# A change to a kernel

A Trainium2 kernel in Tile for eight cores. Each change is traced through the code before it is run; then its result is given, and at the end why.

## The inputs

From the reference program:

~~~python
D_MODEL = 1024
BATCH = 1
SEQ = 1024
DEPTH = 1
CHUNK = 64
CONV_WIDTH = 512
CONV_GROUPS = 8
CONV_TAPS = 3
N_HEADS = 8
HEAD_DIM = 64
ATTN_WIDTH = N_HEADS * HEAD_DIM
D_FF = 4 * D_MODEL
Q_BLOCK = 128
N_MOD = 6
EPS = 1e-6
IN_COLS = 3 * CONV_WIDTH + 3 * ATTN_WIDTH + 2 * D_MODEL
kernel_name = "hybrid_shortconv_stickbreaking_block"
_drawn_inputs = setup_float32
def setup_float32(seed: int = 0) -> dict:
    key = jax.random.key(0)
    ks = jax.random.split(key, 16)
    f32 = jnp.float32
    L, D = DEPTH, D_MODEL
    def nrm(k, shape, fan_in):
        return jax.random.normal(k, shape, f32) * (fan_in ** -0.5)
    def gain(k):
        return 1.0 + 0.05 * jax.random.normal(k, (L, D), f32)
    return {
        "x": jax.random.normal(ks[0], (BATCH, SEQ, D), f32),
        "c": jax.random.normal(ks[1], (BATCH, D), f32),
        "w_ada": nrm(ks[2], (L, D, N_MOD * D), D) * 0.5,
        "b_ada": 0.01 * jax.random.normal(ks[3], (L, N_MOD * D), f32),
        "g_pre_mix": gain(ks[4]),
        "g_post_mix": gain(ks[5]),
        "g_pre_mlp": gain(ks[6]),
        "g_post_mlp": gain(ks[7]),
        "w_in": nrm(ks[8], (L, D, IN_COLS), D),
        "conv_w": nrm(ks[9], (L, CONV_TAPS, CONV_WIDTH), CONV_TAPS),
        "w_proj_conv": nrm(ks[10], (L, CONV_WIDTH, D), CONV_WIDTH),
        "w_proj_attn": nrm(ks[11], (L, ATTN_WIDTH, D), ATTN_WIDTH),
        "w_out": nrm(ks[12], (L, D, D), D),
        "w_mlp_in": nrm(ks[13], (L, D, D_FF), D),
        "w_mlp_out": nrm(ks[14], (L, D_FF, D), D_FF),
    }
def setup_float32(seed=0):
    import zlib
    import numpy as np
    out = dict(_drawn_inputs(seed))
    spreads = {}
    factors = {'b_ada': 3.55, 'g_post_mlp': 2.777}
    for name, (base, spread) in spreads.items():
        noise = np.random.default_rng([zlib.crc32(name.encode()), seed]).standard_normal(out[name].shape)
        drawn = base * np.exp(spread * noise) if base else spread * noise
        out[name] = __import__('jax').numpy.asarray(drawn.astype(out[name].dtype))
    for name, factor in factors.items():
        out[name] = (out[name] * factor).astype(out[name].dtype)
    return out
def setup_inputs():
    return {k: jnp.asarray(v).astype(jnp.bfloat16) for k, v in setup_float32(0).items()}
~~~

## The kernel

This version passes the check below.

~~~python
from contextlib import ExitStack
from concourse import mybir, bass
import concourse.tile as tile
from concourse.libnrt import PhysicalAddress, get_dma_mask_from_physical, logical_to_physical_core_id
ACT = mybir.ActivationFunctionType
ALU = mybir.AluOpType
AX = mybir.AxisListType
BF = mybir.dt.bfloat16
F32 = mybir.dt.float32
ET = mybir.EngineType
G8 = [list(range(8))]
SH = ("core_a", "core_b", "hbm")
EPS = 1e-6
NEG = 30000.0
def input_shard_spec():
    return {
        "x": (None, SH, None),
        "w_ada": (None, SH, None),
        "c": (None, SH),
        "conv_w": (None, None, SH),
        "w_mlp_in": (None, None, "hbm"),
        "w_mlp_out": (None, "hbm", None),
    }
def kernel(tc, ins, outs):
    nc = tc.nc
    x_in = ins["x"][0]
    out = outs[0][0]
    es = ExitStack()
    with es:
        sb = es.enter_context(tc.sbuf_pool(name="sb", bufs=1))
        ps = es.enter_context(tc.psum_pool(name="ps", bufs=1))
        es1 = ExitStack()
        s1 = es1.enter_context(tc.sbuf_pool(name="s1", bufs=1))
        es.enter_context(tc.manual_schedule(engines={ET.PE, ET.Activation, ET.DVE, ET.Pool, ET.SP}))
        def mm_tile(name):
            return ps.tile([128, 512], F32, name=name, tag="mm", bufs=2)
        def zz_tile(name):
            return ps.tile([128, 512], F32, name=name, tag="zz", bufs=4)
        def tp_tile(name):
            return ps.tile([128, 8, 128], BF, name=name, tag="tp", bufs=1)
        def acc_tile(name):
            return ps.tile([128, 512], F32, name=name, tag="acc", bufs=1)
        def small(name, n=1, dt=F32):
            return sb.tile([128, n], dt, name=name)
        def slot(m):
            return 2 * (m % 4) + m // 4
        xr = s1.tile([128, 1024], BF, name="xr")
        nc.sync.dma_start(out=xr[:], in_=x_in)
        wada = s1.tile([128, 6144], BF, name="wada")
        wa_in = ins["w_ada"][0]
        cT = small("cT", 1, BF)
        nc.scalar.dma_start(out=cT[:], in_=ins["c"][:, :].rearrange("b p -> p b"))
        nc.scalar.dma_start(out=wada[:, 1024:2048], in_=wa_in[:, 1024:2048])
        w_in = ins["w_in"][0]
        wraw = s1.tile([128, 8, 640], BF, name="wraw")
        gates = []
        def wcol(s):
            d = nc.sync.dma_start(out=wraw[:, :, 64 * s:64 * s + 64], in_=w_in[:, bass.ds(pid * 64 + 512 * s, 64)].rearrange("(k p) n -> p k n", p=128))
            while gates:
                after(d, gates.pop(), "gate")
        pid = nc.sync.partition_id()
        wcol(3)
        wcol(2)
        epst = small("epst")
        nc.gpsimd.memset(epst[:], EPS)
        dsq = small("dsq")
        nc.scalar.activation(dsq[:], epst[:], ACT.Sqrt)
        ones = small("ones", 128, BF)
        nc.gpsimd.memset(ones[:], 1.0)
        cst = sb.tile([128, 512], BF, name="cst")
        ident = cst[:, 0:128]
        ntri = cst[:, 128:256]
        nones = cst[:, 256:384]
        maskb = cst[:, 384:512]
        nc.gpsimd.affine_select(ident, ones[:], [[-1, 128]], ALU.is_equal, 0.0, base=0, channel_multiplier=1)
        nc.gpsimd.memset(nones, -1.0)
        nc.gpsimd.affine_select(ntri, nones, [[-1, 128]], ALU.is_ge, 0.0, base=0, channel_multiplier=1)
        nc.gpsimd.memset(maskb, -NEG)
        nc.gpsimd.affine_select(maskb, maskb, [[-1, 128]], ALU.is_ge, 0.0, base=0, channel_multiplier=1)
        prm = s1.tile([128, 128], BF, name="prm")
        nc.vector.memset(prm[:], 0.0)
        prm2 = s1.tile([128, 128], BF, name="prm2")
        nc.vector.memset(prm2[:], 0.0)
        nc.sync.dma_start(out=prm[0:48, :], in_=ins["b_ada"][0].rearrange("(j p) -> j p", p=128))
        nc.sync.dma_start(out=prm[48:56, :], in_=ins["g_pre_mix"][0].rearrange("(j p) -> j p", p=128))
        wcol(4)
        nc.sync.dma_start(out=prm2[0:8, :], in_=ins["g_pre_mlp"][0].rearrange("(j p) -> j p", p=128))
        wcol(5)
        chain = []
        depth = [4]
        def hold():
            gates.append(nc.gpsimd.nop())
        def after(d, inst, why):
            tc.add_manual_dep(d.ins, inst.ins.name, mybir.DependencyInfo(mybir.DependencyClass.Sync, mybir.DependencyReason.DATA), reason=why)
        def bulk(dst, src):
            d = nc.sync.dma_start(out=dst, in_=src)
            while gates:
                after(d, gates.pop(), "gate")
            if len(chain) >= depth[0]:
                after(d, chain[-depth[0]], "throttle")
            chain.append(d)
        zcol = small("zcol", 128, BF)
        nc.vector.memset(zcol[:], 0.0)
        onesm = small("onesm", 128, BF)
        nc.gpsimd.memset(onesm[:], 1.0 / 128.0)
        eps2 = small("eps2")
        nc.gpsimd.memset(eps2[:], EPS * EPS)
        mgA = sb.tile([128, 9, 8], F32, name="mgA")
        mgS = sb.tile([128, 9, 8], F32, name="mgS")
        mgB = sb.tile([128, 8, 32], F32, name="mgB")
        HK = [(0, 1), (1, 1), (2, 1), (3, 1), (4, 2), (6, 2)]
        hTq = [s1.tile([128, 8, n, 128], BF, name="hT%d" % k0) for k0, n in HK]
        def hk(k):
            i = max(i for i, (k0, n) in enumerate(HK) if k0 <= k)
            return hTq[i], k - HK[i][0]
        tG = [sb.tile([128, 8, 2, 64], BF, name="tG%d" % w) for w in range(2)]
        Ec = sb.tile([64, 8, 128], BF, name="Ec")
        Ea = sb.tile([64, 8, 128], BF, name="Ea")
        junk = s1.tile([128, 1024], BF, name="junk")
        ssh = small("ssh", 2)
        sse = small("sse")
        rsx = small("rsx")
        nc.scalar.activation(junk[:, 0:512], xr[:, 0:512], ACT.Square, scale=1.0 / 32.0, accum_out=ssh[:, 0:1])
        nc.vector.scalar_tensor_tensor(junk[:, 512:1024], xr[:, 512:1024], 1.0 / 1024.0, xr[:, 512:1024], ALU.mult, ALU.mult, accum_out=ssh[:, 1:2])
        nc.vector.tensor_scalar(sse[:], ssh[:, 1:2], EPS, None, ALU.add)
        nc.scalar.activation(rsx[:], ssh[:, 0:1], ACT.Sqrt, bias=sse[:])
        nc.vector.reciprocal(rsx[:], rsx[:])
        mpA = mm_tile("mpA")
        msA = small("msA", 16)
        dg = small("dg", 128, BF)
        def keep_warm(n, w=512):
            warm = acc_tile("warm")
            for _ in range(n):
                if w <= 128:
                    nc.tensor.matmul(warm[:, 0:w], lhsT=zcol[:], rhs=zcol[:, 0:w], start=True, stop=True)
                else:
                    nc.tensor.matmul(warm[:, 0:w], lhsT=ident, rhs=cst[:, 0:w], start=True, stop=True)
        keep_warm(22, 128)
        xrp = ps.tile([128, 8, 128], BF, name="xrp", tag="zz", bufs=4)
        xrT = sb.tile([128, 8, 128], BF, name="xrT")
        for k in range(8):
            nc.tensor.transpose(xrp[:, slot(k), :], xr[:, k * 128:(k + 1) * 128], ident)
        for j in range(8, 16):
            nc.tensor.matmul(mpA[:, j:j + 1], lhsT=wada[:, j * 128:(j + 1) * 128], rhs=cT[:], start=True, stop=True)
        nc.vector.tensor_scalar(dg[:], ident, rsx[:], None, ALU.mult)
        nc.vector.tensor_copy(msA[:, 8:16], mpA[:, 8:16])
        keep_warm(3, 128)
        xp = [zz_tile("xp") for _ in range(2)]
        xT = s1.tile([128, 8, 128], BF, name="xT")
        for k in range(8):
            nc.tensor.matmul(xp[k // 4][:, (k % 4) * 128:(k % 4 + 1) * 128], lhsT=xr[:, k * 128:(k + 1) * 128], rhs=dg[:], start=True, stop=True)
        def xevac(k0, n, eng):
            dst = xT[:, k0:k0 + n, :].rearrange("p k t -> p (k t)")
            src = xp[k0 // 4][:, (k0 % 4) * 128:(k0 % 4 + n) * 128]
            eng(dst, src)
        xevac(0, 1, nc.vector.tensor_copy)
        xevac(1, 1, nc.scalar.copy)
        xevac(2, 2, nc.vector.tensor_copy)
        xevac(4, 4, nc.scalar.copy)
        nc.scalar.copy(xrT[:], xrp[:])
        prmT_ps = mm_tile("prmT_ps")
        nc.tensor.matmul(prmT_ps[:, 0:128], lhsT=prm[:], rhs=ident, start=True, stop=True)
        prmT = small("prmT", 128)
        nc.vector.tensor_copy(prmT[:], prmT_ps[:, 0:128])
        nc.vector.tensor_scalar(mgA[:, 8, :], prmT_ps[:, 8:16], 1.0, None, ALU.add)
        nc.vector.tensor_copy(mgS[:, 8, :], prmT_ps[:, 0:8])
        cs = ExitStack()
        cc = cs.enter_context(tc.collective(replica_groups=G8, shared_outs=[mgA[:, 0:8, :], mgS[:, 0:8, :]] + [t[:] for t in hTq] + [mgB[:], tG[0][:], tG[1][:], Ec[:], Ea[:]], sems=12))
        sA, sB, sAt, sGA, sGB, sS = cc.sems[:6]
        sC = sB
        sX = cc.sems[6:12]
        iA = cc.remote_dma_broadcast_einops(mgA[:, 0:8, :], msA[:, 8:16], remote_sem=sA, repeat="R p f -> S p R f")
        iX = []
        def xsend(i):
            k0, n = HK[i]
            iX.append(cc.remote_dma_broadcast_einops(hTq[i][:].rearrange("p r k t -> p r (k t)"), xT[:, k0:k0 + n, :].rearrange("p k t -> p (k t)"), remote_sem=sX[i], repeat="R p f -> S p R f"))
        xsend(0)
        xsend(1)
        hold()
        wsh = nc.sync.dma_start(out=wada[:, 0:1024], in_=wa_in[:, 0:1024])
        after(wsh, gates.pop(), "gate")
        for i in range(2, 5):
            xsend(i)
        cc.wait_inc(sA, iA, acquire=[mgA[:, 0:8, :]])
        keep_warm(8)
        def mod_sum(mg, lo, n, nm):
            md = small("md" + nm, n)
            nc.vector.tensor_reduce(md[:], mg[:].rearrange("p r j -> p j r"), axis=AX.X, op=ALU.add)
            nc.vector.tensor_tensor(md[:], md[:], prmT[:, lo:lo + n], ALU.add)
            return md
        md1 = small("md1", 8)
        nc.vector.tensor_reduce(md1[:], mgA[:].rearrange("p r j -> p j r"), axis=AX.X, op=ALU.add)
        gs1 = small("gs1", 8)
        nc.vector.tensor_tensor(gs1[:], md1[:], prmT[:, 48:56], ALU.mult)
        sh1 = small("sh1", 8, BF)
        mdS = small("mdS", 8)
        for i in range(3):
            cc.wait_inc(sX[i], iX[i], acquire=[hTq[i][:]])
        def shift_send():
            mpS = acc_tile("mpS")
            for j in range(8):
                nc.tensor.matmul(mpS[:, j:j + 1], lhsT=wada[:, j * 128:(j + 1) * 128], rhs=cT[:], start=True, stop=True)
            nc.vector.tensor_copy(msA[:, 0:8], mpS[:, 0:8])
            iS = cc.remote_dma_broadcast_einops(mgS[:, 0:8, :], msA[:, 0:8], remote_sem=sS, repeat="R p f -> S p R f")
            xsend(5)
            hold()
            for i in range(3, 5):
                cc.wait_inc(sX[i], iX[i], acquire=[hTq[i][:]])
            cc.wait_inc(sS, iS, acquire=[mgS[:, 0:8, :]])
            cc.wait_inc(sX[5], iX[5], acquire=[hTq[5][:]])
            nc.vector.tensor_reduce(mdS[:], mgS[:].rearrange("p r j -> p j r"), axis=AX.X, op=ALU.add)
            nc.vector.tensor_copy(sh1[:], mdS[:])
            late_loads()
        wt = s1.tile([128, 8, 640], BF, name="wt")
        def wscale(k, lo, hi, act=False, pool=False):
            if act:
                nc.scalar.activation(wt[:, k, lo:hi], wraw[:, k, lo:hi], ACT.Copy, scale=gs1[:, k:k + 1])
            elif pool:
                nc.gpsimd.tensor_scalar(wt[:, k, lo:hi], wraw[:, k, lo:hi], gs1[:, k:k + 1], None, ALU.mult)
            else:
                nc.vector.tensor_scalar(wt[:, k, lo:hi], wraw[:, k, lo:hi], gs1[:, k:k + 1], None, ALU.mult)
        wscale(0, 128, 256)
        wscale(1, 128, 256)
        wscale(0, 256, 384, act=True)
        wscale(1, 256, 384, act=True)
        for k in range(2, 8):
            wscale(k, 128, 384, act=(k % 4 == 2))
        dsp = small("dsp")
        nc.scalar.activation(dsp[:], epst[:], ACT.Softplus)
        wpc = sb.tile([128, 4, 1024], BF, name="wpc")
        wpa = sb.tile([128, 4, 1024], BF, name="wpa")
        wo = sb.tile([128, 8, 1024], BF, name="wo")
        w1 = ins["w_mlp_in"][0]
        w2 = ins["w_mlp_out"][0]
        NG = 4
        wis, wos = [], []
        loads = []
        def load_group(g, pool, bufs):
            a = pool.tile([128, 8, 512], BF, name="wi", tag="w8", bufs=bufs)
            b = pool.tile([128, 4, 1024], BF, name="wmo", tag="w8", bufs=bufs)
            wis.append(a)
            wos.append(b)
            for h in range(4):
                bulk(a[:, 2 * h:2 * h + 2, :], w1[256 * h:256 * (h + 1), g * 512:(g + 1) * 512].rearrange("(k p) n -> p k n", p=128))
                yield
            for h in range(4):
                bulk(b[:, h:h + 1, :], w2[g * 512 + 128 * h:g * 512 + 128 * (h + 1), :].rearrange("(k p) n -> p k n", p=128))
                yield
        def load(n):
            for _ in range(n):
                while loads and next(loads[0], "end") == "end":
                    loads.pop(0)
        def late_loads():
            wcol(0)
            wcol(1)
            nc.sync.dma_start(out=prm2[8:16, :], in_=ins["g_post_mix"][0].rearrange("(j p) -> j p", p=128))
            nc.sync.dma_start(out=prm2[16:24, :], in_=ins["g_post_mlp"][0].rearrange("(j p) -> j p", p=128))
            for i in range(2):
                nc.sync.dma_start(out=prm2[32:35, 64 * i:64 * i + 64], in_=ins["conv_w"][0])
            nc.sync.dma_start(out=wraw[:, :, 384:640], in_=w_in[:, bass.ds(pid * 256 + 3072, 256)].rearrange("(k p) n -> p k n", p=128))
            for q in range(4):
                bulk(wada[:, 2048 + 1024 * q:3072 + 1024 * q], wa_in[:, 2048 + 1024 * q:3072 + 1024 * q])
            for dst, nm in ((wpc, "w_proj_conv"), (wpa, "w_proj_attn")):
                for h in range(4):
                    bulk(dst[:, h:h + 1, :], ins[nm][0][128 * h:128 * (h + 1), :].rearrange("(s p) n -> p s n", p=128))
            for h, n in [(0, 1), (1, 1), (2, 1), (3, 1), (4, 1), (5, 1), (6, 2)]:
                bulk(wo[:, h:h + n, :], ins["w_out"][0][128 * h:128 * (h + n), :].rearrange("(k p) n -> p k n", p=128))
            loads.extend([load_group(0, sb, 4), load_group(1, sb, 4)])
            load(6)
        bias = small("bias", 5)
        bq = small("bq")
        bg = small("bg", 2)
        def biasmm(gs):
            pb = acc_tile("pb")
            for g in gs:
                for k in range(8):
                    nc.tensor.matmul(pb[:, g:g + 1], lhsT=wraw[:, k, g * 128:(g + 1) * 128], rhs=sh1[:, k:k + 1], start=(k == 0), stop=(k == 7))
            for lo, hi in ((0, 1), (1, 3), (3, 5)):
                if lo in gs:
                    nc.vector.tensor_copy(bias[:, lo:hi], pb[:, lo:hi])
        def hx(k, c):
            t, i = hk(k)
            return t[:, 4 * c:4 * c + 4, i, :]
        def proj(p, g, c, ks):
            for k in ks:
                nc.tensor.matmul(p[:], lhsT=wt[:, k, g * 128:(g + 1) * 128], rhs=hx(k, c), start=(k == 0), stop=(k == 7))
        qT = s1.tile([128, 1024], BF, name="qT")
        nc.gpsimd.memset(qT[64:128, :], 0.0)
        kvT = s1.tile([128, 1024], BF, name="kvT")
        vN = s1.tile([128, 8, 128], BF, name="vN")
        nc.gpsimd.memset(vN[:, :, 64:128], 0.0)
        bS = s1.tile([128, 512], BF, name="bS")
        uS = s1.tile([128, 1024], BF, name="uS")
        vc = s1.tile([128, 514], BF, name="vc")
        nc.vector.memset(vc[0:64, 0:2], 0.0)
        H = [slice(0, 512), slice(512, 1024)]
        p1 = [None, None]
        p2 = [None, None]
        for c in range(2):
            mk = zz_tile if c == 0 else mm_tile
            p1[c], p2[c] = mk("p1"), mk("p2")
        for k in range(4):
            for c in range(2):
                proj(p1[c], 1, c, [k])
            for c in range(2):
                proj(p2[c], 2, c, [k])
            if k == 2:
                shift_send()
        for k in range(8):
            wscale(k, 0, 128, pool=True)
        for k in range(8):
            wscale(k, 384, 640, pool=True)
        def u_evac(c):
            nc.vector.tensor_scalar(uS[64:128, H[c]], p1[c][0:64, :], bias[0:64, 1:2], None, ALU.add)
        def kv_evac(c):
            nc.vector.tensor_scalar(kvT[:, H[c]], p2[c][:], bias[:, 2:3], None, ALU.add)
        for c in range(2):
            proj(p1[c], 1, c, range(4, 6))
            proj(p2[c], 2, c, range(4, 6))
        biasmm([1, 2])
        nc.vector.tensor_scalar(bq[:], bias[:, 1:2], 0.125, None, ALU.mult)
        for c in range(2):
            proj(p1[c], 1, c, range(6, 8))
            nc.scalar.activation(qT[0:64, H[c]], p1[c][64:128, :], ACT.Identity, bias=bq[64:128, :], scale=0.125)
            proj(p2[c], 2, c, range(6, 8))
            kv_evac(c)
            if c == 0:
                u_evac(0)
        prmT2_ps = tp_tile("prmT2_ps")
        nc.tensor.transpose(prmT2_ps[:, 0, :], prm2[:], ident)
        prmT2 = small("prmT2", 128)
        oC = s1.tile([64, 1024], BF, name="oC")
        tg = [sb.tile([128, 8, 2, 64], BF, name="tg%d" % w) for w in range(2)]
        msB = small("msB", 32)
        incs = {}
        tanhs = []
        phase = {"exp": False}
        def vN_make(c):
            vp = tp_tile("vp")
            for t in range(4 * c, 4 * c + 4):
                nc.tensor.transpose(vp[:, t, :], kvT[:, t * 128:(t + 1) * 128], ident)
            ts = slice(4 * c, 4 * c + 4)
            nc.vector.tensor_copy(vN[:, ts, 0:64], vp[:, ts, 64:128])
        mpBt = []
        mpj = list(range(32))
        def modb_mm(n):
            if not mpBt:
                mpBt.append(ps.tile([128, 512], F32, name="mpB", tag="tp", bufs=1))
            for _ in range(n):
                j = mpj.pop(0)
                nc.tensor.matmul(mpBt[0][:, j:j + 1], lhsT=wada[:, (16 + j) * 128:(17 + j) * 128], rhs=cT[:], start=True, stop=True)
        def f_modb():
            nc.vector.tensor_copy(msB[:], mpBt[0][:, 0:32])
            incs["B"] = cc.remote_dma_broadcast_einops(mgB[:], msB[:], remote_sem=sB, repeat="R p f -> S p R f")
            cc.wait_inc(sB, incs["B"] + incs["C"], acquire=[Ec[:], mgB[:]])
        p0 = [None, None]
        def f_p0(c, n):
            def run():
                if n == 0:
                    p0[c] = mm_tile("p0")
                proj(p0[c], 0, c, range(2 * n, 2 * n + 2))
            return run
        def p0_evac(c):
            P = slice(64 * c, 64 * c + 64)
            nc.vector.scalar_tensor_tensor(vc[P, 2:514], p0[c][64:128, :], bias[64:128, 0:1], uS[64:128, H[c]], ALU.add, ALU.mult)
            nc.vector.tensor_scalar(bS[P, :], p0[c][0:64, :], bias[0:64, 0:1], None, ALU.add)
        def conv_taps():
            nc.vector.tensor_copy(vc[64:128, 0:2], vc[0:64, 512:514])
            ya = s1.tile([128, 512], BF, name="ya")
            yb = s1.tile([128, 512], BF, name="yb")
            nc.vector.tensor_scalar(ya[:], vc[:, 2:514], prmT2[:, 34:35], None, ALU.mult)
            nc.vector.scalar_tensor_tensor(yb[:], vc[:, 1:513], prmT2[:, 33:34], ya[:], ALU.mult, ALU.add)
            nc.vector.scalar_tensor_tensor(ya[:], vc[:, 0:512], prmT2[:, 32:33], yb[:], ALU.mult, ALU.add)
            for c in range(2):
                P = slice(64 * c, 64 * c + 64)
                nc.vector.tensor_tensor(oC[:, H[c]], ya[P, :], bS[P, :], ALU.mult)
            incs["C"] = cc.remote_dma_broadcast_einops(Ec[:], oC[:].rearrange("p (s f) -> p s f", s=8), remote_sem=sC, rearrange="R p S f -> S p R f")
        def f_wg():
            biasmm([0, 3, 4])
            nc.vector.tensor_scalar(bg[:], bias[:, 3:5], 0.5, None, ALU.mult)
        pgs = {}
        def f_pg(w, j, n):
            def run():
                if n == 0:
                    pgs[w, j] = mm_tile("pg")
                for k in range(2 * n, 2 * n + 2):
                    t, i = hk(k)
                    nc.tensor.matmul(pgs[w, j][:], lhsT=wt[:, k, 384 + 128 * j:512 + 128 * j], rhs=t[:, :, i, 64 * w:64 * w + 64], start=(k == 0), stop=(k == 7))
                if n == 3:
                    tanhs.append((w, j))
                    if phase["exp"]:
                        flush_tanh()
            return run
        def flush_tanh():
            while tanhs:
                w, j = tanhs.pop(0)
                nc.scalar.activation(tg[w][:, :, j, :], pgs[w, j][:].rearrange("p (s t) -> p s t", s=8), ACT.Tanh, bias=bg[:, j:j + 1], scale=0.5)
        def gates_send(w):
            return cc.remote_dma_broadcast_einops(tG[w][:].rearrange("p r j t -> p r (j t)"), tg[w][:].rearrange("p s j t -> p s (j t)"), remote_sem=(sGA, sGB)[w], rearrange="R p S f -> S p R f")
        mods = []
        gs2 = small("gs2", 8)
        vcols = []
        def modvecs():
            md2 = mod_sum(mgB, 16, 32, "b")
            nc.vector.scalar_tensor_tensor(gs2[:], md2[:, 16:24], 1.0, prmT2[:, 0:8], ALU.add, ALU.mult)
            for lo, gcol, sc in ((0, 8, 0.5), (24, 16, 1.0)):
                v = small("v%d" % gcol, 8)
                nc.vector.scalar_tensor_tensor(v[:].rearrange("p (i h) -> p h i", h=2), md2[:, lo:lo + 8].rearrange("p (h i) -> p h i", h=2), sc, prmT2[:, gcol:gcol + 8].rearrange("p (h i) -> p h i", h=2), ALU.mult, ALU.mult)
                vcols.append(v)
            mods.append(md2)
        fillers = [f_p0(c, n) for c in range(2) for n in range(4)]
        fillers += [f_pg(w, j, n) for w in range(2) for j in range(2) for n in range(4)]
        def fill(n):
            for _ in range(n):
                if fillers:
                    fillers.pop(0)()
        sp, Ss, zs, ats, po = {}, {}, {}, {}, {}
        oS = s1.tile([64, 1024], BF, name="oS")
        def qlo(i, c):
            return max(0, 128 * (i - 4 * c))
        def zt(i, c):
            p = zz_tile("pz")
            lo = qlo(i, c)
            diag = i >= 4 * c
            nc.tensor.matmul(p[:, lo:512], lhsT=kvT[:, i * 128:(i + 1) * 128], rhs=qT[:, c * 512 + lo:(c + 1) * 512], start=True, stop=not diag)
            if diag:
                nc.tensor.matmul(p[:, lo:lo + 128], lhsT=ident, rhs=maskb, start=False, stop=True)
            s = s1.tile([128, 512], BF, name="sp", tag="sp", bufs=8)
            nc.scalar.activation(s[:, lo:512], p[:, lo:512], ACT.Softplus)
            zs[i, c], sp[i, c] = p, s
            last = 4 * c + 3
            if i == last - 1:
                Ss[i, c] = sp[last, c]
            elif i < last - 1:
                S = s1.tile([128, 512], BF, name="S", tag="S", bufs=6)
                l1, l2 = qlo(i + 1, c), qlo(i + 2, c)
                if l2 > l1:
                    nc.vector.tensor_copy(S[:, l1:l2], sp[i + 1, c][:, l1:l2])
                nc.vector.tensor_tensor(S[:, l2:512], Ss[i + 1, c][:, l2:512], sp[i + 1, c][:, l2:512], ALU.add)
                Ss[i, c] = S
        def tri(i, c):
            p = zs[i, c]
            lo = qlo(i, c)
            last = 4 * c + 3
            nc.tensor.matmul(p[:, lo:512], lhsT=ntri, rhs=sp[i, c][:, lo:512], start=False, stop=(i == last), skip_group_check=True)
            if i < last:
                l1 = qlo(i + 1, c)
                nc.tensor.matmul(p[:, l1:512], lhsT=nones, rhs=Ss[i, c][:, l1:512], start=False, stop=True, skip_group_check=True)
            a = s1.tile([128, 512], BF, name="aT", tag="aT", bufs=4)
            nc.scalar.activation(a[:, lo:512], p[:, lo:512], ACT.Exp)
            ats[i, c] = a
        def av(i, c):
            lo = qlo(i, c)
            if i == 4 * c + 3:
                po[c] = acc_tile("po")
            nc.tensor.matmul(po[c][:, lo:512], lhsT=vN[:, i, :], rhs=ats[i, c][:, lo:512], start=(i == 4 * c + 3), stop=(i == 0), skip_group_check=True)
            if i == 0:
                nc.vector.tensor_copy(oS[:, H[c]], po[c][0:64, :])
        P1 = [(i, 0) for i in (3, 2, 1, 0)]
        P2 = [(i, 1) for i in (7, 6, 5, 4)]
        P3 = [(i, 1) for i in (3, 2, 1, 0)]
        def exp_on(on):
            phase["exp"] = on
            if on:
                flush_tanh()
        u_evac(1)
        for t in P1[:2]:
            zt(*t)
        f_wg()
        for t in P1[2:]:
            zt(*t)
        nc.vector.tensor_copy(prmT2[:], prmT2_ps[:, 0, :])
        fill(4)
        for t in P1:
            tri(*t)
        p0_evac(0)
        vN_make(0)
        fill(2)
        for n, (t, u) in enumerate(zip(P1, P2)):
            av(*t)
            zt(*u)
        vN_make(1)
        fill(2)
        p0_evac(1)
        for t in P2:
            tri(*t)
        conv_taps()
        fill(2)
        for n, (t, u) in enumerate(zip(P2, P3)):
            modb_mm(4)
            av(*t)
            modb_mm(4)
            zt(*u)
        f_modb()
        fill(2)
        for t in P3[:2]:
            tri(*t)
        exp_on(True)
        for t in P3[2:]:
            tri(*t)
        fill(4)
        modvecs()
        Ec2 = sb.tile([128, 4, 128], BF, name="Ec2")
        Ea2 = sb.tile([128, 4, 128], BF, name="Ea2")
        def pair_sum(e2, e):
            ev = e[:].rearrange("p (s two) f -> p s two f", two=2)
            for h in range(2):
                nc.vector.tensor_copy(e2[64 * h:64 * h + 64], ev[:, :, h, :])
        pair_sum(Ec2, Ec)
        for t in P3:
            av(*t)
        iAt = cc.remote_dma_broadcast_einops(Ea[:], oS[:].rearrange("p (s f) -> p s f", s=8), remote_sem=sAt, rearrange="R p S f -> S p R f")
        iGA = gates_send(0)
        hold()
        load(100)
        shx = sb.tile([128, 8, 64], BF, name="shx")
        gsx = sb.tile([128, 8, 64], BF, name="gsx")
        nc.gpsimd.tensor_copy(shx[:].rearrange("p (i h) t -> p i h t", h=2), mods[0][:, 8:16].rearrange("p (h i) -> p i h", h=2).unsqueeze(3).to_broadcast([128, 4, 2, 64]))
        nc.gpsimd.tensor_copy(gsx[:].rearrange("p (i h) t -> p i h t", h=2), gs2[:].rearrange("p (h i) -> p i h", h=2).unsqueeze(3).to_broadcast([128, 4, 2, 64]))
        cc.wait_inc(sGA, iGA, acquire=[tG[0][:]])
        cc.wait_inc(sAt, iAt, acquire=[Ea[:]])
        def wk(name, dt=F32, n=512):
            return sb.tile([128, n], dt, name=name, tag=name, bufs=1)
        def m3(ap):
            return ap.rearrange("p (m t) -> p m t", t=64)
        def colb(v, lo, n):
            return v[:, lo:lo + n].unsqueeze(2).to_broadcast([128, n, 64])
        def rowb(v, n):
            return v[:, 0:64].unsqueeze(1).to_broadcast([128, n, 64])
        def ymm(E, wgt, w):
            p = zz_tile("py")
            for m in range(8):
                for q in range(4):
                    nc.tensor.matmul(p[:, m * 64:(m + 1) * 64], lhsT=wgt[:, q, m * 128:(m + 1) * 128], rhs=E[:, q, 64 * w:64 * w + 64], start=(q == 0), stop=(q == 3))
            return p
        def gate(w, i):
            return tG[w][:, 4 * i:4 * i + 4, :, :].rearrange("p r j t -> p (r j) t")
        m1, mT, pm, sqA, sqX, um, st, x1T, gx, h2T, sd, es_, e4, Ds = ({} for _ in range(14))
        HH = [slice(0, 256), slice(256, 512)]
        def merge_c(w, p):
            m1[w] = wk("m1", BF)
            nc.vector.scalar_tensor_tensor(m3(m1[w][:]), gate(w, 0), 1.0, m3(p[:]), ALU.add, ALU.mult)
        def merge_a(w, p):
            m2 = wk("m2", BF)
            mT[w] = wk("mT", BF)
            for h in range(2):
                nc.vector.scalar_tensor_tensor(m3(m2[:, HH[h]]), gate(w, 1)[:, 4 * h:4 * h + 4, :], 1.0, m3(p[:, HH[h]]), ALU.add, ALU.mult)
            for h in range(2):
                nc.vector.tensor_tensor(mT[w][:, HH[h]], m1[w][:, HH[h]], m2[:, HH[h]], ALU.add)
        def wout(w):
            pm[w] = [zz_tile("pm"), zz_tile("pm")]
            for m in (0, 4, 1, 5, 2, 6, 3, 7):
                for k in range(8):
                    s_ = slot(m)
                    nc.tensor.matmul(pm[w][s_ // 4][:, (s_ % 4) * 64:(s_ % 4 + 1) * 64], lhsT=wo[:, k, m * 128:(m + 1) * 128], rhs=mT[w][:, k * 64:(k + 1) * 64], start=(k == 0), stop=(k == 7))
        def c1(w):
            sqA[w] = wk("sqA%d" % w, BF)
            um[w] = wk("um", BF)
            for h in range(2):
                nc.scalar.activation(sqA[w][:, HH[h]], pm[w][h][:, 0:256], ACT.Square, scale=0.5 / 32.0)
                nc.vector.tensor_tensor(m3(um[w][:, HH[h]]), m3(pm[w][h][:, 0:256]), colb(vcols[0], 4 * h, 4), ALU.mult)
        def stat(w, q, extra=None, hook=None):
            st[w] = acc_tile("st")
            for m in range(8):
                if hook is not None and m % 4 == 0:
                    hook(m // 4)
                nc.tensor.matmul(st[w][:, 0:64], lhsT=ones[:], rhs=q[:, m * 64:(m + 1) * 64], start=(m == 0), stop=(m == 7 and extra is None))
            if extra is not None:
                nc.tensor.matmul(st[w][:, 0:64], lhsT=onesm[:], rhs=extra[:], start=False, stop=True)
        def dup(t):
            return t[:].rearrange("p (two t) -> p two t", two=2)
        def stdup(w):
            return st[w][:, 0:64].unsqueeze(1).to_broadcast([128, 2, 64])
        def c3a(w):
            sd[w] = small("sd%d" % w, 128, BF)
            es_[w] = small("es%d" % w, 64, BF)
            nc.scalar.activation(dup(sd[w]), stdup(w), ACT.Sqrt, bias=epst[:])
            nc.scalar.activation(es_[w][:], st[w][:, 0:64], ACT.Identity, bias=eps2[:], scale=EPS)
        def c3(w):
            t = wk("xs", BF)
            x1T[w] = wk("x1T%d" % w, BF)
            sqX[w] = wk("sqX%d" % w, BF)
            for h in range(2):
                nc.vector.tensor_tensor(m3(t[:, HH[h]]), xrT[:, 4 * h:4 * h + 4, 64 * w:64 * w + 64], rowb(sd[w], 4), ALU.mult)
            for h in range(2):
                nc.vector.tensor_tensor(m3(x1T[w][:, HH[h]]), m3(t[:, HH[h]]), m3(um[w][:, HH[h]]), ALU.add)
                nc.scalar.activation(sqX[w][:, HH[h]], x1T[w][:, HH[h]], ACT.Square, scale=1.0 / 32.0)
        def c3g(w):
            gx[w] = wk("gx", BF)
            nc.vector.tensor_tensor(m3(gx[w][:]), m3(x1T[w][:]), gsx[:], ALU.mult)
        def c5(w):
            D = small("D%d" % w, 128, BF)
            Ds[w] = D
            nc.scalar.activation(dup(D), stdup(w), ACT.Sqrt)
            t = wk("xs", BF)
            h2T[w] = wk("h2T%d" % w, BF)
            for h in range(2):
                nc.vector.tensor_tensor(m3(t[:, HH[h]]), shx[:, 4 * h:4 * h + 4, :], rowb(D, 4), ALU.mult)
            for h in range(2):
                nc.vector.tensor_tensor(m3(h2T[w][:, HH[h]]), m3(t[:, HH[h]]), m3(gx[w][:, HH[h]]), ALU.add)
        def sqrt_table():
            nc.scalar.activation(dsq[:], epst[:], ACT.Sqrt)
        x1n = [sb.tile([128, 512], BF, name="x1n%d" % w) for w in range(2)]
        nat = {}
        def natural(w):
            nat[w] = tp_tile("tx")
            def hook(h):
                if h == 0:
                    for i in range(4):
                        nc.tensor.transpose(nat[w][:, i, :], x1T[w][:, i * 128:(i + 1) * 128], ident)
            return hook
        def natural_evac(w):
            stn = acc_tile("stn")
            for i, v in enumerate((sd[w], Ds[w])):
                nc.tensor.matmul(stn[:, i:i + 1], lhsT=v[:], rhs=onesm[:, 0:1], start=True, stop=True)
            sn = small("sn%d" % w, 2)
            e4[w] = small("e4%d" % w)
            nc.vector.reciprocal(sn[:, 0:1], stn[:, 0:1])
            nc.vector.tensor_copy(sn[:, 1:2], stn[:, 1:2])
            nc.vector.tensor_tensor(sn[:, 1:2], sn[:, 1:2], sn[:, 1:2], ALU.mult)
            nc.vector.scalar_tensor_tensor(e4[w][:], sn[:, 1:2], EPS, sn[:, 1:2], ALU.mult, ALU.mult)
            nc.scalar.activation(x1n[w][:], nat[w][:, 0:4, :].rearrange("p m t -> p (m t)"), ACT.Copy, scale=sn[:, 0:1])
        pycA = ymm(Ec2, wpc, 0)
        fill(6)
        pair_sum(Ea2, Ea)
        merge_c(0, pycA)
        pyaA = ymm(Ea2, wpa, 0)
        fill(100)
        iGB = gates_send(1)
        sqrt_table()
        merge_a(0, pyaA)
        wout(0)
        pycB = ymm(Ec2, wpc, 1)
        c1(0)
        stat(0, sqA[0])
        pyaB = ymm(Ea2, wpa, 1)
        cc.wait_inc(sGB, iGB, acquire=[tG[1][:]])
        cs.close()
        es1.close()
        s2 = es.enter_context(tc.sbuf_pool(name="s2", bufs=1, reuse_waits="tile"))
        load(100)
        loads.extend(load_group(g, s2, 4) for g in range(2, NG))
        load(100)
        fin = [s2.tile([128, 8, 512], BF, name="fin%d" % i) for i in range(2)]
        h2P = [s2.tile([128, 512], BF, name="h2P%d" % i) for i in range(2)]
        FR = [s2.tile([128, 512], BF, name="FR%d" % i) for i in range(2)]
        FS = [s2.tile([128, 512], BF, name="FS%d" % i) for i in range(2)]
        cf = es.enter_context(tc.collective(replica_groups=G8, shared_outs=[f[:] for f in h2P + FR + fin], sems=10))
        def pair_inc():
            incs_ = set()
            for r in range(8):
                a_ = logical_to_physical_core_id(r, 0, trn_type="TRN2")
                b_ = logical_to_physical_core_id(r ^ 1, 0, trn_type="TRN2")
                incs_.add(bin(get_dma_mask_from_physical(a_, b_)).count("1"))
            assert len(incs_) == 1
            return incs_.pop()
        def pair_send(dst, src, sem):
            for arm in tc.SwitchCoreId([ET.Pool], n=256):
                me = arm.logical % 8
                mate = logical_to_physical_core_id(arm.logical - me + (me ^ 1), arm.pa.node_id, trn_type="TRN2")
                tgt = PhysicalAddress.from_phys(mate)
                cf.remote_dma(dst[:], src[:], remote_sem=sem, pid=tgt.pnc, routing_id=tgt.rid, dma_engine_mask=get_dma_mask_from_physical(arm.pa.phys, tgt.phys))
        def pair_wait(dst, sem):
            cf.wait_inc(sem, pair_inc(), acquire=[dst[:]])
        c3a(0)
        merge_c(1, pycB)
        c3(0)
        PTM = (5, 3)
        stat(0, sqX[0], es_[0], natural(0))
        merge_a(1, pyaB)
        c3g(0)
        c5(0)
        pair_send(h2P[0], h2T[0], cf.sems[0])
        wout(1)
        c1(1)
        natural_evac(0)
        ffs = {}
        pT = {"a": [mm_tile("pT0") for _ in range(2)]}
        def hsrc(w):
            return {"a": h2T, "b": h2T, "p": h2P, "q": h2P}[w]["apbq".index(w) // 2]
        def mlp_in(g, w):
            p = zz_tile("pff")
            for j in range(4):
                for k in range(8):
                    nc.tensor.matmul(p[:, j * 64:(j + 1) * 64], lhsT=wis[g][:, k, j * 128:(j + 1) * 128], rhs=hsrc(w)[:, slot(k) * 64:(slot(k) + 1) * 64], start=(k == 0), stop=(k == 7))
            rl = s2.tile([128, 256], BF, name="rl", tag="rl", bufs=2)
            nc.scalar.activation(rl[:], p[:, 0:256], ACT.Relu)
            f = s2.tile([128, 256], BF, name="ff", tag="ff", bufs=5)
            nc.vector.tensor_tensor(f[:], rl[:], rl[:], ALU.mult)
            ffs[g, w] = f
        def ptc(w, m):
            m = slot(m)
            if w in "pq":
                return pT[w][0][:, m * 64:(m + 1) * 64]
            b, i = (0, m) if m < PTM[0] else (1, m - PTM[0])
            return pT[w][b][:, i * 64:(i + 1) * 64]
        def mlp_out(g, w):
            f = ffs[g, w]
            firsts = (0,) if w in "pq" else (0, PTM[0])
            for m in (0, 4, 1, 5, 2, 6, 3, 7):
                for j in range(4):
                    nc.tensor.matmul(ptc(w, m), lhsT=wos[g][:, j, m * 128:(m + 1) * 128], rhs=f[:, j * 64:(j + 1) * 64], start=(g == 0 and j == 0 and slot(m) in firsts), stop=(g == NG - 1 and j == 3), skip_group_check=True)
        def partial_send(w):
            i = "pq".index(w)
            p = pT.pop(w)[0]
            nc.vector.tensor_copy(FS[i][:, 0:256], p[:, 0:256])
            nc.scalar.copy(FS[i][:, 256:512], p[:, 256:512])
            pair_send(FR[i], FS[i], cf.sems[2 + i])
        def inject(w):
            i = "ab".index(w)
            pair_wait(FR[i], cf.sems[2 + i])
            n = 64 * PTM[0]
            nc.tensor.matmul(pT[w][0][:, 0:n], lhsT=ident, rhs=FR[i][:, 0:n], start=False, stop=True, skip_group_check=True)
            nc.tensor.matmul(pT[w][1][:, 0:512 - n], lhsT=ident, rhs=FR[i][:, n:512], start=False, stop=True, skip_group_check=True)
        outr = out.rearrange("(r p) f -> p r f", p=128)
        sqT = {}
        oU = {}
        summed = []
        def inject_dve():
            pair_wait(FR[0], cf.sems[2])
            n = 64 * PTM[0]
            sm_ = s2.tile([128, 512], BF, name="sumA")
            nc.vector.tensor_tensor(sm_[:, 0:n], pT["a"][0][:, 0:n], FR[0][:, 0:n], ALU.add)
            nc.vector.tensor_tensor(sm_[:, n:512], pT["a"][1][:, 0:512 - n], FR[0][:, n:512], ALU.add)
            summed.append(sm_)
        def tail_evac(w):
            sqT[w] = s2.tile([128, 9, 64], BF, name="sqT", tag="sqT", bufs=2)
            oU[w] = s2.tile([128, 8, 64], BF, name="oU", tag="oU", bufs=2)
            R = (slice(0, PTM[0]), slice(PTM[0], 8))
            def src(b):
                if w == 0:
                    return summed[0][:].rearrange("p (m t) -> p m t", t=64)[:, R[b], :]
                return pT["ab"[w]][b][:, 0:64 * PTM[b]].rearrange("p (m t) -> p m t", t=64)
            def sq_(b):
                nc.scalar.activation(sqT[w][:, R[b], :], src(b), ACT.Square, scale=1.0 / 32.0)
            def ou_(b):
                nc.vector.tensor_tensor(oU[w][:, R[b], :], src(b), vcols[1][:, R[b]].unsqueeze(2).to_broadcast([128, PTM[b], 64]), ALU.mult)
            sq_(0)
            nc.gpsimd.tensor_copy(sqT[w][:, 8, :], sqT[w][:, 0, :])
            ou_(0)
            sq_(1)
            ou_(1)
        def tail_send(w):
            st = acc_tile("st")
            tpt = tp_tile("tpt")
            def tr(i):
                nc.tensor.transpose(tpt[:, i, :], oU[w][:, 2 * i:2 * i + 2, :].rearrange("p s t -> p (s t)"), ident)
            def sm(s_, n):
                nc.tensor.matmul(st[:, 0:1], lhsT=sqT[w][:, s_:s_ + 2, :].rearrange("p s t -> p (s t)"), rhs=ones[:, 0:1], start=(n == 0), stop=(n == 7))
            for n, s_ in enumerate((0, 1, 2, 3, 4, 5, 6, 7)):
                sm(s_, n)
            for i in range(4):
                tr(i)
            sf = small("sf%d" % w)
            rf = small("rf%d" % w)
            nc.scalar.activation(sf[:], st[:, 0:1], ACT.Sqrt, bias=e4[w][:])
            nc.vector.reciprocal(rf[:], sf[:])
            f = fin[w]
            Q = [slice(0, 256), slice(256, 512)]
            tflat = tpt[:, 0:4, :].rearrange("p m t -> p (m t)")
            for q in Q:
                nc.vector.scalar_tensor_tensor(f[:, 0, q], tflat[:, q], rf[:], x1n[w][:, q], ALU.mult, ALU.add)
            pcs = [(q, h) for q in Q for h in range(2)] if w else [(slice(0, 512), h) for h in range(2)]
            s0 = (4, 6)[w]
            W = slice(64 * w, 64 * w + 64)
            HP = [slice(0, 64), slice(64, 128)]
            for arm in tc.SwitchCoreId([ET.Pool, ET.SP], n=256):
                me = arm.logical % 8
                base = arm.logical - me
                root = logical_to_physical_core_id(base, arm.pa.node_id, trn_type="TRN2")
                tgt = PhysicalAddress.from_phys(root)
                mask = get_dma_mask_from_physical(arm.pa.phys, tgt.phys)
                if me == 0:
                    cf.wait_entry_barrier(synchronizes=[f[:]])
                    inc = sum(bin(get_dma_mask_from_physical(logical_to_physical_core_id(base + r, arm.pa.node_id, trn_type="TRN2"), tgt.phys)).count("1") for r in range(1, 8))
                    first = 0
                    for i, (q, h) in enumerate(pcs):
                        cf.wait_inc(cf.sems[s0 + i], inc, acquire=[f[HP[h], first:8, q]])
                        nc.sync.dma_start(out=outr[W, first:8, 512 * h + q.start:512 * h + q.stop], in_=f[HP[h], first:8, q])
                else:
                    for i, (q, h) in enumerate(pcs):
                        cf.remote_dma(f[HP[h], me, q], f[HP[h], 0, q], remote_sem=cf.sems[s0 + i], pid=tgt.pnc, routing_id=tgt.rid, dma_engine_mask=mask)
        A, B = 0, 1
        def stats1():
            stat(1, sqA[1])
            c3a(1)
            c3(1)
            c3g(1)
        def stats2():
            stat(1, sqX[1], es_[1], natural(1))
            c5(1)
            pair_send(h2P[1], h2T[1], cf.sems[1])
        def evac_a():
            tail_evac(A)
            for f in fin:
                nc.vector.memset(f[:, 0, 0:2], 0.0)
        ops = {
            "s1": stats1,
            "s2": stats2,
            "n1": lambda: natural_evac(1),
            "wp": lambda: pair_wait(h2P[0], cf.sems[0]),
            "wq": lambda: pair_wait(h2P[1], cf.sems[1]),
            "sp": lambda: partial_send("p"),
            "sq": lambda: partial_send("q"),
            "ja": inject_dve,
            "jb": lambda: inject("b"),
            "eA": evac_a,
            "tA": lambda: tail_send(A),
        }
        plan = "ia0 s1 ia1 oa0 wp ip0 oa1 ip1 s2 op0 ia2 op1 ip2 n1 oa2 ia3 op2 ip3 oa3 op3 wq sp iq0 iq1 oq0 iq2 ja eA oq1 iq3 tA oq2 ib0 oq3 sq ib1 ob0 ib2 ob1 ib3 jb ob2 ob3"
        for op in plan.split():
            if op in ops:
                ops[op]()
                continue
            g, w = int(op[2]), op[1]
            if op[0] == "i":
                mlp_in(g, w)
            else:
                if g == 0 and w != "a":
                    pT[w] = [mm_tile("pT1") for _ in range(2)] if w == "b" else [zz_tile("pT2")]
                mlp_out(g, w)
        tail_evac(B)
        tail_send(B)
~~~

## The check

Each version is built for the chip and then run in the instruction-level simulator with its race detector on. The run must end, and the outputs must be finite and agree with the reference within bounds. A version can fail by a data race, a semaphore race, a deadlock, NaN or inf, wrong values, a read of memory that it has not written, or a refusal by the build. The simulator fills memory that was never written with NaN and refuses most reads of bytes that still belong to an earlier tile. Tile gives a tile its slot at its first write; tiles of one tag take their slots in the order in which the code first writes them, while other ready work may be reordered; a deadlock over slots is found when the kernel is built.

## Change 1, to the kernel above

~~~diff
--- before.py
+++ after.py
@@ -65,6 +65,22 @@
         nc.gpsimd.memset(epst[:], EPS)
         dsq = small("dsq")
         nc.scalar.activation(dsq[:], epst[:], ACT.Sqrt)
+        mgA = sb.tile([128, 9, 8], F32, name="mgA")
+        mgS = sb.tile([128, 9, 8], F32, name="mgS")
+        mgB = sb.tile([128, 8, 32], F32, name="mgB")
+        HK = [(0, 1), (1, 1), (2, 1), (3, 1), (4, 2), (6, 2)]
+        hTq = [s1.tile([128, 8, n, 128], BF, name="hT%d" % k0) for k0, n in HK]
+        def hk(k):
+            i = max(i for i, (k0, n) in enumerate(HK) if k0 <= k)
+            return hTq[i], k - HK[i][0]
+        tG = [sb.tile([128, 8, 2, 64], BF, name="tG%d" % w) for w in range(2)]
+        Ec = sb.tile([64, 8, 128], BF, name="Ec")
+        Ea = sb.tile([64, 8, 128], BF, name="Ea")
+        cs = ExitStack()
+        cc = cs.enter_context(tc.collective(replica_groups=G8, shared_outs=[mgA[:, 0:8, :], mgS[:, 0:8, :]] + [t[:] for t in hTq] + [mgB[:], tG[0][:], tG[1][:], Ec[:], Ea[:]], sems=12))
+        sA, sB, sAt, sGA, sGB, sS = cc.sems[:6]
+        sC = sB
+        sX = cc.sems[6:12]
         ones = small("ones", 128, BF)
         nc.gpsimd.memset(ones[:], 1.0)
         cst = sb.tile([128, 512], BF, name="cst")
@@ -105,17 +121,6 @@
         nc.gpsimd.memset(onesm[:], 1.0 / 128.0)
         eps2 = small("eps2")
         nc.gpsimd.memset(eps2[:], EPS * EPS)
-        mgA = sb.tile([128, 9, 8], F32, name="mgA")
-        mgS = sb.tile([128, 9, 8], F32, name="mgS")
-        mgB = sb.tile([128, 8, 32], F32, name="mgB")
-        HK = [(0, 1), (1, 1), (2, 1), (3, 1), (4, 2), (6, 2)]
-        hTq = [s1.tile([128, 8, n, 128], BF, name="hT%d" % k0) for k0, n in HK]
-        def hk(k):
-            i = max(i for i, (k0, n) in enumerate(HK) if k0 <= k)
-            return hTq[i], k - HK[i][0]
-        tG = [sb.tile([128, 8, 2, 64], BF, name="tG%d" % w) for w in range(2)]
-        Ec = sb.tile([64, 8, 128], BF, name="Ec")
-        Ea = sb.tile([64, 8, 128], BF, name="Ea")
         junk = s1.tile([128, 1024], BF, name="junk")
         ssh = small("ssh", 2)
         sse = small("sse")
@@ -142,8 +147,8 @@
             nc.tensor.transpose(xrp[:, slot(k), :], xr[:, k * 128:(k + 1) * 128], ident)
         for j in range(8, 16):
             nc.tensor.matmul(mpA[:, j:j + 1], lhsT=wada[:, j * 128:(j + 1) * 128], rhs=cT[:], start=True, stop=True)
+        nc.vector.tensor_copy(msA[:, 8:16], mpA[:, 8:16])
         nc.vector.tensor_scalar(dg[:], ident, rsx[:], None, ALU.mult)
-        nc.vector.tensor_copy(msA[:, 8:16], mpA[:, 8:16])
         keep_warm(3, 128)
         xp = [zz_tile("xp") for _ in range(2)]
         xT = s1.tile([128, 8, 128], BF, name="xT")
@@ -154,21 +159,16 @@
             src = xp[k0 // 4][:, (k0 % 4) * 128:(k0 % 4 + n) * 128]
             eng(dst, src)
         xevac(0, 1, nc.vector.tensor_copy)
-        xevac(1, 1, nc.scalar.copy)
-        xevac(2, 2, nc.vector.tensor_copy)
-        xevac(4, 4, nc.scalar.copy)
-        nc.scalar.copy(xrT[:], xrp[:])
         prmT_ps = mm_tile("prmT_ps")
         nc.tensor.matmul(prmT_ps[:, 0:128], lhsT=prm[:], rhs=ident, start=True, stop=True)
         prmT = small("prmT", 128)
         nc.vector.tensor_copy(prmT[:], prmT_ps[:, 0:128])
         nc.vector.tensor_scalar(mgA[:, 8, :], prmT_ps[:, 8:16], 1.0, None, ALU.add)
         nc.vector.tensor_copy(mgS[:, 8, :], prmT_ps[:, 0:8])
-        cs = ExitStack()
-        cc = cs.enter_context(tc.collective(replica_groups=G8, shared_outs=[mgA[:, 0:8, :], mgS[:, 0:8, :]] + [t[:] for t in hTq] + [mgB[:], tG[0][:], tG[1][:], Ec[:], Ea[:]], sems=12))
-        sA, sB, sAt, sGA, sGB, sS = cc.sems[:6]
-        sC = sB
-        sX = cc.sems[6:12]
+        xevac(1, 1, nc.scalar.copy)
+        xevac(2, 2, nc.vector.tensor_copy)
+        xevac(4, 4, nc.scalar.copy)
+        nc.scalar.copy(xrT[:], xrp[:])
         iA = cc.remote_dma_broadcast_einops(mgA[:, 0:8, :], msA[:, 8:16], remote_sem=sA, repeat="R p f -> S p R f")
         iX = []
         def xsend(i):
@@ -201,8 +201,8 @@
             for j in range(8):
                 nc.tensor.matmul(mpS[:, j:j + 1], lhsT=wada[:, j * 128:(j + 1) * 128], rhs=cT[:], start=True, stop=True)
             nc.vector.tensor_copy(msA[:, 0:8], mpS[:, 0:8])
+            xsend(5)
             iS = cc.remote_dma_broadcast_einops(mgS[:, 0:8, :], msA[:, 0:8], remote_sem=sS, repeat="R p f -> S p R f")
-            xsend(5)
             hold()
             for i in range(3, 5):
                 cc.wait_inc(sX[i], iX[i], acquire=[hTq[i][:]])
@@ -253,11 +253,11 @@
         def late_loads():
             wcol(0)
             wcol(1)
+            nc.sync.dma_start(out=wraw[:, :, 384:640], in_=w_in[:, bass.ds(pid * 256 + 3072, 256)].rearrange("(k p) n -> p k n", p=128))
             nc.sync.dma_start(out=prm2[8:16, :], in_=ins["g_post_mix"][0].rearrange("(j p) -> j p", p=128))
             nc.sync.dma_start(out=prm2[16:24, :], in_=ins["g_post_mlp"][0].rearrange("(j p) -> j p", p=128))
             for i in range(2):
                 nc.sync.dma_start(out=prm2[32:35, 64 * i:64 * i + 64], in_=ins["conv_w"][0])
-            nc.sync.dma_start(out=wraw[:, :, 384:640], in_=w_in[:, bass.ds(pid * 256 + 3072, 256)].rearrange("(k p) n -> p k n", p=128))
             for q in range(4):
                 bulk(wada[:, 2048 + 1024 * q:3072 + 1024 * q], wa_in[:, 2048 + 1024 * q:3072 + 1024 * q])
             for dst, nm in ((wpc, "w_proj_conv"), (wpa, "w_proj_attn")):
@@ -304,7 +304,7 @@
                 proj(p1[c], 1, c, [k])
             for c in range(2):
                 proj(p2[c], 2, c, [k])
-            if k == 2:
+            if k == 3:
                 shift_send()
         for k in range(8):
             wscale(k, 0, 128, pool=True)
@@ -326,8 +326,6 @@
             kv_evac(c)
             if c == 0:
                 u_evac(0)
-        prmT2_ps = tp_tile("prmT2_ps")
-        nc.tensor.transpose(prmT2_ps[:, 0, :], prm2[:], ident)
         prmT2 = small("prmT2", 128)
         oC = s1.tile([64, 1024], BF, name="oC")
         tg = [sb.tile([128, 8, 2, 64], BF, name="tg%d" % w) for w in range(2)]
@@ -469,10 +467,12 @@
         f_wg()
         for t in P1[2:]:
             zt(*t)
-        nc.vector.tensor_copy(prmT2[:], prmT2_ps[:, 0, :])
         fill(4)
         for t in P1:
             tri(*t)
+        prmT2_ps = tp_tile("prmT2_ps")
+        nc.tensor.transpose(prmT2_ps[:, 0, :], prm2[:], ident)
+        nc.vector.tensor_copy(prmT2[:], prmT2_ps[:, 0, :])
         p0_evac(0)
         vN_make(0)
         fill(2)
~~~

### Trace

1. Hunks in order.
 - `mgA`, `mgS`, `mgB`, `HK`, `hTq`, `tG`, `Ec`, `Ea` and the opening of `cc` with its 12 semaphores move up, before `ones` is made. The old copies of these lines go.
 - The `msA[:, 8:16]` copy goes ahead of `dg` on DVE.
 - `xevac(1..4)` and the `xrT` copy go after the `prmT`, `mgA[:, 8, :]` and `mgS[:, 8, :]` writes.
 - In `shift_send`, `xsend(5)` goes before the `sS` broadcast.
 - In `late_loads`, the `wraw[:, :, 384:640]` load goes before the small `prm2` loads.
 - `shift_send()` fires at `k == 3` in place of `k == 2`.
 - The `prmT2_ps` transpose (tag `tp`, one buffer) moves from before the attention part to after `tri` of P1, next to its copy.

2. Does the early `cc` lose a name or a semaphore? `G8`, `sb`, `s1` and `ExitStack` exist already. The list of shared outputs is the same 13 regions: two, six, then five. `sems[:6]` and `[6:12]` give the same twelve. `mgA[:, 8, :]` and `mgS[:, 8, :]` lie outside the shared rows 0:8, so the later DVE writes do not meet peer writes. What the builder emits at the opening is not printed.

3. DVE order: `msA` needs only `mpA`, whose matmuls need `wada[:, 1024:2048]` and `cT`, both ungated loads. `dg` needs `rsx`. Neither feeds the other, so no cycle forms.

4. Does the moved `xevac` hold up a bank? Tag `zz` has four buffers: `xrp` 1, `xp` 2 and 3, then `p1[0]` 4, and `p2[0]` takes a released slot. The `xevac` calls and the `xrT` copy release the first three slots and still precede `p2[0]`. `prmT_ps` takes the second `mm` buffer and needs `prm`, loaded without a gate. The sends read `xT` after all four evacuations in code order.

5. `xsend(5)` before the `sS` broadcast: distinct semaphores `sX[5]` and `sS`, distinct destinations `hTq[5]` and `mgS`. The waits stay `sX[3]`, `sX[4]`, `sS`, `sX[5]`; every peer sends all of these before waiting on them, so no cross-core cycle appears.

6. `late_loads`: `wcol(0)` still takes the gate from `hold()`. The wide `wraw` columns 384:640 and the `prm2` rows 8:24 and 32:35 are disjoint and have no reader before this point in the code.

7. `k == 3`: which `hTq` tiles are acquired before which projection? Before the loop stands `for i in range(3): cc.wait_inc(sX[i], iX[i], acquire=[hTq[i][:]])`, covering i = 0, 1, 2. `hk(0)`, `hk(1)` and `hk(2)` return `hTq[0]`, `hTq[1]`, `hTq[2]`, so trips 0 to 2 are ordered.

8. Trip k = 3: `hk(3)` picks i = 3, since `HK[3] = (3, 1)`, and `hx` gives `hTq[3][:, 4c:4c+4, 0, :]`. Four matmuls, `p1` and `p2` with c = 0 and 1, read it. The only acquire of `hTq[3]` is `for i in range(3, 5): cc.wait_inc(sX[i], ...)` inside `shift_send`. Before the change that ran at the end of trip 2; now it runs after those four matmuls.

9. Can another wait order the read? The matmul's other operand is `wt[:, 3, ...]`, scaled by `gs1`, which hangs on `sA`. `sA` counts the `mgA` broadcast only. `sX[2]` counts only the `hTq[2]` broadcast. The Trainium skill's DMA page says completion is not FIFO per issuing engine and that an earlier DMA through the same engine gives no write order; only the full semaphore shows that data has landed. So neither wait proves that `hTq[3]` has arrived. Seven peers' writes have no edge to this core's matmul.

10. What does the read see? `xsend(3)` is issued before the `sA` wait, and PE first does 12 wide matmuls for k = 0, 1, 2 behind the scaling. The 256 KiB of `hTq[3]` has therefore most likely landed, giving right bytes with an unordered pair. If it has not, the bytes are unwritten fill.

11. Trips k = 4 to 7 come after `shift_send`, where `hTq[4]` and `hTq[5]` are acquired; they are ordered.

12. `prmT2_ps` move: between the old and new places `fill(4)` runs only `f_p0` for c = 0, which uses tag `mm`. `p0_evac` does not read `prmT2`; its first reader is `conv_taps`, later. Tag `tp` runs `prmT2_ps`, `vp`, `vp`, `mpB`, each released by its copy. This closes.

13. Weighing: the missing acquire of `hTq[3]` before the k = 3 matmuls holds on every schedule. A peer's write and the PE read of the same SBUF bytes are unordered, which the race detector should report. An unwritten read is the second possibility, if the transfer is late. No deadlock or refusal was found. The forecast is a data race.

Verdict before the run: it fails with a data race (chance of passing: 4 in 100).

### Result

The version failed with a data race.

~~~text
concourse.bass_interp.WorkerRaceCondition: Worker process crashed during simulation: 1 (exit code 1), 2 (exit code 1), 3 (exit code 1)
Worker 1 raised bass_rust.RaceCondition: Multi-core race on hT3_126: prior op issued by core 2, current op issued by core 0 (detected on core 0)
READ(hT3_126) without proper synchronization with prior op WRITE(hT3_126) that updates collective_9_88 to 4, but this READ only waited on collective_9_88 >= 0.
Prior Instruction I-246 :  PL RemoteDMABroadcastHostgenTriggerAnt wait:S[DMAHOSTGEN1_88]>=16 out=[dt.bfloat16@hT3_126_set:[[1024, 128], [1, 1024]]] in=[dt.bfloat16@xT_220_set+384:[[1024, 128], [1, 128]]] contiguous_bytes=256 remote_sem=110 remote_sem_name=collective_9_88 local_sem_update=SyncUpdate(sync_type='semaphore', id=126, ant_name='DMAHOSTGEN1_88', update_mode='sem-add-imm', update_value=16, update_reg=None) src_stride_d=0 src_stride_i=262144 src_stride_j=0 dst_stride_s=256 dst_stride_i=262144 dst_stride_j=0 dim_i=128 dim_j=1 dst_shared=False cce=0 cce_dtype=0 replica_group_size=8 port_ [cut]
Current Instruction I-311 :  PE Matmult wait:S[DMAHOSTGEN1_88]>=32 out=[dt.float32@p1_295_set:[[512, 128], [1, 512]]] in=[dt.bfloat16@hT3_126_set:[[1024, 128], [1, 512]], dt.bfloat16@wt_267_set+2048:[[5120, 128], [1, 128]]] start_tensor_calc=False stop_tensor_calc=False tile_size=(128, 128) tile_position=(0, 0) ldweights=False  layer=timed_kernel
Prior Instruction Traceback:
File "kernel.py", line 183, in kernel
xsend(i)
File "kernel.py", line 176, in xsend
iX.append(cc.remote_dma_broadcast_einops(hTq[i][:].rearrange("p r k t -> p r (k t)"), xT[:, k0:k0 + n, :].rearrange("p k t -> p (k t)"), remote_sem=sX[i], repeat="R p f -> S p R f"))
Current Instruct
~~~

## Trying a fix

Step 8 found it: core 2's I-246 writes hT3_126 from xT+384, and core 0's I-311 reads it with wt+2048 (3 * 640 + 128: k = 3, g = 1), waiting on collective_9_88 >= 0. The acquire must precede trip 3; extending the earlier loop keeps the `k == 3` placement.

~~~diff
--- before.py
+++ after.py
@@ -195,5 +195,5 @@
         sh1 = small("sh1", 8, BF)
         mdS = small("mdS", 8)
-        for i in range(3):
+        for i in range(4):
             cc.wait_inc(sX[i], iX[i], acquire=[hTq[i][:]])
         def shift_send():
@@ -205,5 +205,5 @@
             iS = cc.remote_dma_broadcast_einops(mgS[:, 0:8, :], msA[:, 0:8], remote_sem=sS, repeat="R p f -> S p R f")
             hold()
-            for i in range(3, 5):
+            for i in range(4, 5):
                 cc.wait_inc(sX[i], iX[i], acquire=[hTq[i][:]])
             cc.wait_inc(sS, iS, acquire=[mgS[:, 0:8, :]])
~~~

All reads of `hTq[3]`, from trip 3 on, now follow its declared count, and `hTq[4]` and `hTq[5]` are still acquired before trip 4. Each count is announced once. `xsend(3)` stands before the moved wait and needs nothing from the projections, so no cycle across cores appears. What remains is a fault that the race hid, in the early opening of `cc` or in the moved sends; none is visible in the printed lines. Chance of passing: 90 in 100.

The patched version passed the check.

The run confirms that acquiring `hTq[3]` before the loop orders the k = 3 reads; the patched version was not run on a chip. This is a cure: the matmuls now wait for the full count. `shift_send()` stays at `k == 3`; only the acquire of `hTq[3]` goes back ahead of trip 3, and `range(4, 5)` keeps each count declared once. The other moves passed only together; no run tested one alone.

## Why change 1 failed

The deciding rule is settled from the tools: `cc.wait_inc` declares a count, and this core's later accesses to the buffers in `acquire=` wait for it; its earlier ones do not.

Before the change, the call at the end of trip 2 declared the count of `hTq[3]` ahead of the k = 3 matmuls, and that alone protected them.

On a chip the same read could take stale bytes from a slow peer (not run): the printed code leaves no wait between that push and the matmul, so this is not only the checker objecting.

The trace in hindsight. The forecast was right. Step 8 decided it; step 9 holds too, and excluded `sA` and `sX[2]` as substitutes. Step 10's "most likely landed" is a timing guess that the result does not settle. The unwritten read that step 13 ranks second is the same pair, and the patched version orders it. That version still has the moves of steps 2 to 6 and 12, and the simulator reported no fault in them.

To carry over. When a call that declares `cc.wait_inc(..., acquire=...)` moves later past other code, such as matmul trips, map each access that it passes to its received tile and check that the acquire still stands before that tile's first read or write, unless another wait orders that access.
